# A change to a kernel

A Trainium2 kernel in Tile for eight cores. Each change is traced through the code before it is run; then its result is given, and at the end why.

## The reference

~~~python
import jax, jax.numpy as jnp
from jax import lax
import numpy as np
D_MODEL = 1024
BATCH = 1
SEQ = 2048
DEPTH = 1
DEC_BATCH = 1
DEC_SEQ = 4096
PAST_LEN = 128
D_MIX = D_MODEL
CHUNK = 128
A_HEADS = 4
A_WIDTH = 3 * D_MIX // 8
A_HEAD_DIM = A_WIDTH // A_HEADS
POOL_WINDOWS = (2, 4, 8, 16)
B_GROUPS = len(POOL_WINDOWS)
B_WIDTH = 3 * D_MIX // 8
B_GROUP_DIM = B_WIDTH // B_GROUPS
C_GROUPS = 4
C_WIDTH = D_MIX - A_WIDTH - B_WIDTH
C_GROUP_DIM = C_WIDTH // C_GROUPS
SPLIT_WIDTHS = (A_WIDTH, A_WIDTH, A_WIDTH, B_WIDTH, B_WIDTH, C_WIDTH, C_WIDTH)
IN_WIDTH = sum(SPLIT_WIDTHS)
EPS = 1e-6
kernel_name = "hybrid_sgu_pool_fourier_encoder"
def rms_norm(x, g):
    xf = x.astype(jnp.float32)
    y = xf * lax.rsqrt(jnp.mean(xf * xf, axis=-1, keepdims=True) + EPS)
    return (y * g.astype(jnp.float32)).astype(x.dtype)
def layer_norm(x, g, b):
    xf = x.astype(jnp.float32)
    mu = jnp.mean(xf, axis=-1, keepdims=True)
    var = jnp.mean(jnp.square(xf - mu), axis=-1, keepdims=True)
    y = (xf - mu) * lax.rsqrt(var + EPS)
    return (y * g.astype(jnp.float32) + b.astype(jnp.float32)).astype(x.dtype)
def mixer_a(u, v, ln_g, ln_b, w_s, b_s):
    bsz, s, _ = u.shape
    u = jax.nn.gelu(u)
    v = jax.nn.gelu(v).reshape(bsz, s // CHUNK, CHUNK, A_HEADS, A_HEAD_DIM)
    v = layer_norm(v, ln_g.reshape(A_HEADS, A_HEAD_DIM), ln_b.reshape(A_HEADS, A_HEAD_DIM))
    mixed = jnp.einsum('hpq,bcqhd->bcphd', w_s, v) + b_s.T[None, None, :, :, None]
    return u * mixed.reshape(bsz, s, A_WIDTH)
def mixer_b(z, w_b, scale_b):
    bsz, s, _ = z.shape
    zf = z.astype(jnp.float32)
    csum = jnp.concatenate([jnp.zeros((bsz, 1, B_WIDTH), jnp.float32), lax.cumsum(zf, axis=1)], axis=1)
    pos = jnp.arange(s, dtype=jnp.int32)
    outs = []
    for g, w in enumerate(POOL_WINDOWS):
        lo = jnp.clip(pos - w // 2, 0, s)
        hi = jnp.clip(pos + w // 2, 0, s)
        sl = slice(g * B_GROUP_DIM, (g + 1) * B_GROUP_DIM)
        cs = csum[..., sl]
        mean = (cs[:, hi] - cs[:, lo]) / (hi - lo).astype(jnp.float32)[None, :, None]
        outs.append(mean - zf[..., sl])
    pooled = jnp.concatenate(outs, axis=-1).astype(z.dtype).reshape(bsz, s, B_GROUPS, B_GROUP_DIM)
    y = jnp.einsum('bsgc,gcd->bsgd', pooled, w_b).reshape(bsz, s, B_WIDTH)
    return y * scale_b
def mixer_c(z, w_c):
    bsz, s, _ = z.shape
    zg = z.astype(jnp.float32).reshape(bsz, s, C_GROUPS, C_GROUP_DIM)
    f = jnp.fft.fft2(zg, axes=(1, 3), norm="ortho").real.astype(z.dtype)
    return jnp.einsum('bsgc,gcd->bsgd', f, w_c).reshape(bsz, s, C_WIDTH)
def encoder_layer(x, pre_g, w_in, a_ln_g, a_ln_b, a_w_s, a_b_s, b_w, b_scale, c_w, w_out, post_g):
    h = rms_norm(x, pre_g)
    proj = jnp.einsum('bsd,de->bse', h, w_in)
    offsets = list(np.cumsum(SPLIT_WIDTHS)[:-1])
    a_u, a_v, a_gate, b_in, b_gate, c_in, c_gate = jnp.split(proj, offsets, axis=-1)
    ya = mixer_a(a_u, a_v, a_ln_g, a_ln_b, a_w_s, a_b_s) * jax.nn.silu(a_gate)
    yb = mixer_b(b_in, b_w, b_scale) * jax.nn.silu(b_gate)
    yc = mixer_c(c_in, c_w) * jax.nn.silu(c_gate)
    y = jnp.einsum('bse,ed->bsd', jnp.concatenate([ya, yb, yc], axis=-1), w_out)
    return x + rms_norm(y, post_g)
def trunk(x, pre_norm_g, w_in, a_ln_g, a_ln_b, a_w_s, a_b_s, b_w, b_scale, c_w, w_out, post_norm_g):
    for l in range(DEPTH):
        x = encoder_layer(x, pre_norm_g[l], w_in[l], a_ln_g[l], a_ln_b[l], a_w_s[l], a_b_s[l],
                          b_w[l], b_scale[l], c_w[l], w_out[l], post_norm_g[l])
    return x
def setup_float32(seed: int = 0) -> dict:
    key = jax.random.key(0)
    ks = jax.random.split(key, 14)
    f32 = jnp.float32
    nrm = lambda k, shape, s: (jax.random.normal(k, shape, f32) * s)
    return {
        "x_prompt": nrm(ks[0], (BATCH, SEQ, D_MODEL), 1.0),
        "x_sample": nrm(ks[1], (DEC_BATCH, DEC_SEQ, D_MODEL), 1.0),
        "pre_norm_g": 1.0 + nrm(ks[2], (DEPTH, D_MODEL), 0.05),
        "w_in": nrm(ks[3], (DEPTH, D_MODEL, IN_WIDTH), D_MODEL ** -0.5),
        "a_ln_g": 1.0 + nrm(ks[4], (DEPTH, A_WIDTH), 0.05),
        "a_ln_b": nrm(ks[5], (DEPTH, A_WIDTH), 0.02),
        "a_w_s": nrm(ks[6], (DEPTH, A_HEADS, CHUNK, CHUNK), CHUNK ** -0.5),
        "a_b_s": 1.0 + nrm(ks[7], (DEPTH, A_HEADS, CHUNK), 0.1),
        "b_w": nrm(ks[8], (DEPTH, B_GROUPS, B_GROUP_DIM, B_GROUP_DIM), B_GROUP_DIM ** -0.5),
        "b_scale": 1.0 + nrm(ks[9], (DEPTH, B_WIDTH), 0.1),
        "c_w": nrm(ks[10], (DEPTH, C_GROUPS, C_GROUP_DIM, C_GROUP_DIM), C_GROUP_DIM ** -0.5),
        "w_out": nrm(ks[11], (DEPTH, D_MIX, D_MODEL), D_MIX ** -0.5),
        "post_norm_g": 1.0 + nrm(ks[12], (DEPTH, D_MODEL), 0.05),
    }
def reference_float32(x_prompt, x_sample, pre_norm_g, w_in, a_ln_g, a_ln_b, a_w_s, a_b_s, b_w, b_scale, c_w, w_out, post_norm_g):
    y_prompt = trunk(x_prompt, pre_norm_g, w_in, a_ln_g, a_ln_b, a_w_s, a_b_s, b_w, b_scale, c_w, w_out, post_norm_g)
    y_sample = trunk(x_sample, pre_norm_g, w_in, a_ln_g, a_ln_b, a_w_s, a_b_s, b_w, b_scale, c_w, w_out, post_norm_g)
    return (y_prompt, y_sample)
_drawn_inputs = setup_float32
def setup_float32(seed=0):
    import zlib
    import numpy as np
    out = dict(_drawn_inputs(seed))
    spreads = {}
    factors = {'a_ln_g': 3.569, 'a_ln_b': 7.547}
    for name, (base, spread) in spreads.items():
        noise = np.random.default_rng([zlib.crc32(name.encode()), seed]).standard_normal(out[name].shape)
        drawn = base * np.exp(spread * noise) if base else spread * noise
        out[name] = __import__('jax').numpy.asarray(drawn.astype(out[name].dtype))
    for name, factor in factors.items():
        out[name] = (out[name] * factor).astype(out[name].dtype)
    return out
def setup_inputs():
    return {k: jnp.asarray(v).astype(jnp.bfloat16) for k, v in setup_float32(0).items()}
def reference(**inputs):
    out = reference_float32(**{k: v.astype(jnp.float32) for k, v in inputs.items()})
    return jax.tree.map(lambda v: v.astype(jnp.bfloat16), out)
~~~

## The kernel

This version passes the check below. Lines that stand in the diff are not repeated here, as marked.

~~~python
import contextlib
import ml_dtypes
import numpy as np
import concourse.bass as bass
from concourse import mybir
from concourse.libnrt import (
    PhysicalAddress,
    get_dma_mask_from_physical,
    logical_to_physical_core_id,
)
AF = mybir.ActivationFunctionType
ALU = mybir.AluOpType
ENG = mybir.EngineType
BF = mybir.dt.bfloat16
F32 = mybir.dt.float32
GROUPS = [list(range(8))]
EPS = 1e-6
D = 1024
NT = 6
HEAD = 96
N_DRAM = 4
N_WARM = 10
WINDOWS = (2, 4, 8, 16)
PIECES = [(0, 0, 96, 0), (0, 96, 32, 1), (1, 0, 64, 1), (1, 64, 64, 2), (2, 0, 32, 2), (2, 32, 32, 3), (2, 64, 64, 3)]
C_ID = 0
C_F64 = 128
C_S1 = C_F64 + 256
C_D2S = C_S1 + 512
C_D2P = C_D2S + 256
C_TS = C_D2P + 256
C_TP = C_TS + 256
C_BC = C_TP + 256
C_BP = C_BC + 512
C_BN = C_BP + 32
C_ALL = C_BN + 32
def input_shard_spec():
    rows = (None, ("core_a", "core_b", "hbm"), None)
    return {"x_prompt": rows, "x_sample": rows}
def _bands(first, last):
    out = np.zeros((128, 4, 128))
    s = np.arange(128)
    for g, w in enumerate(WINDOWS):
        lo, hi = s - w // 2, s + w // 2
        clo = np.maximum(lo, 0) if first else lo
        chi = np.minimum(hi, 128) if last else hi
        for j in range(128):
            a, b = max(lo[j], 0), min(hi[j], 128)
            out[a:b, g, j] = 1.0 / (chi[j] - clo[j])
        out[s, g, s] -= 1.0
    return out
def _halo_coeffs():
    prev, nxt = np.zeros((8, 4, 8)), np.zeros((8, 4, 8))
    for g, w in enumerate(WINDOWS):
        for j in range(8):
            for i in range(8):
                if i - 8 >= j - w // 2:
                    prev[i, g, j] = 1.0 / w
                if 128 + i < 120 + j + w // 2:
                    nxt[i, g, j] = 1.0 / w
    return prev, nxt
def _tables():
    t = np.zeros((128, C_ALL))
    t[:, C_ID : C_ID + 128] = np.eye(128)
    k = np.arange(64)
    ang = 2 * np.pi * np.outer(k, k) / 64
    for i, f in enumerate((np.cos(ang) / 8, np.sin(ang) / 8)):
        for g in range(2):
            t[64 * g : 64 * g + 64, C_F64 + 128 * i + 64 * g : C_F64 + 128 * i + 64 * g + 64] = f
    k = np.arange(128)
    ang = 2 * np.pi * (np.outer(k, k) % 128) / 128
    c, s = np.cos(ang) / np.sqrt(128), np.sin(ang) / np.sqrt(128)
    t[:, C_S1 : C_S1 + 512] = np.concatenate([c, -s, -s, -c], axis=1)
    for col_d, col_t, n2 in ((C_D2S, C_TS, 32), (C_D2P, C_TP, 16)):
        nc_ = 128 // n2
        s2 = np.arange(128) // nc_
        ch = np.arange(128) % nc_
        ang = 2 * np.pi * (np.outer(s2, s2) % n2) / n2
        same = (ch[:, None] == ch[None, :]) * (0.5 / np.sqrt(n2))
        t[:, col_d : col_d + 128] = np.cos(ang) * same
        t[:, col_d + 128 : col_d + 256] = np.sin(ang) * same
        ang = 2 * np.pi * np.outer(s2, np.arange(128)) / (128 * n2)
        t[:, col_t : col_t + 128] = np.cos(ang)
        t[:, col_t + 128 : col_t + 256] = -np.sin(ang)
    t[:, C_BC : C_BC + 512] = _bands(False, False).reshape(128, 512)
    prev, nxt = _halo_coeffs()
    t[120:128, C_BP : C_BP + 32] = prev.reshape(8, 32)
    t[0:8, C_BN : C_BN + 32] = nxt.reshape(8, 32)
    per = np.zeros((8, 128, 512 + 512 + 64))
    for r in range(8):
        per[r, :, 0:512] = _bands(r == 0, False).reshape(128, 512)
        per[r, :, 512:1024] = _bands(False, r == 7).reshape(128, 512)
        if r > 0:
            per[r, 16 * (r - 1) + 8 : 16 * (r - 1) + 16, 1024:1056] = prev.reshape(8, 32)
        if r < 7:
# ... lines 95 to 102 stand in the diff
    table = nc.inline_tensor(table, name="table_static")
    per_core = nc.inline_tensor(per_core, name="table_percore")
    w_in = ins["w_in"][0].rearrange("(k p) e -> p k e", p=128)
    w_out = ins["w_out"][0].rearrange("(k p) e -> p k e", p=128)
    xs, xp = ins["x_sample"][0], ins["x_prompt"][0]
    send_s = nc.dram_tensor("send_s", [8, 512, 64], BF)
    send_p = nc.dram_tensor("send_p", [8, 256, 64], BF)
    recv_s = nc.dram_tensor("recv_s", [8, 512, 64], BF)
    recv_p = nc.dram_tensor("recv_p", [8, 256, 64], BF)
    rs_d = nc.dram_tensor("rs_d", [NT, 128], F32)
    land = nc.dram_tensor("land", [7, N_DRAM, 128, D], BF)
    with contextlib.ExitStack() as ctx:
        P = lambda name, bufs, **kw: ctx.enter_context(tc.tile_pool(name=name, bufs=bufs, **kw))
        cst = P("cst", 1)
        wrk = P("wrk", 2)
        sml = P("sml", 4)
        early = contextlib.ExitStack()
        erl = early.enter_context(tc.tile_pool(name="erl", bufs=1))
        mm = P("mm", 4, space=bass.MemoryType.PSUM)
        mo = P("mo", 2, space=bass.MemoryType.PSUM)
        ctx.enter_context(tc.manual_schedule(engines={ENG.PE, ENG.Activation, ENG.DVE, ENG.Pool, ENG.SP}))
        tab = cst.tile([128, C_ALL], BF, name="tab")
        x = cst.tile([128, NT, D], BF, name="x")
        win = cst.tile([128, 8, 2432], BF, name="win")
        wout = cst.tile([128, 8, D], BF, name="wout")
        gpre = cst.tile([128, 8], BF, name="gpre")
        hT = cst.tile([128, 8, NT * 128], BF, name="hT")
        ident = tab[:, C_ID : C_ID + 128]
        def rows_of(b):
            return slice(256 * b, 256 * b + 256)
        def load_w(c0, c1):
            nc.sync.dma_start(out=win[:, :, c0:c1], in_=w_in[:, :, c0:c1])
        def x_rows(j):
            return xs[128 * j : 128 * j + 128, :] if j < 4 else xp[128 * (j - 4) : 128 * (j - 4) + 128, :]
        xT = erl.tile([128, 8, NT * 128], BF, name="xT")
        nc.scalar.dma_start(out=gpre[:], in_=ins["pre_norm_g"][0].rearrange("(k p) -> p k", p=128))
        nc.sync.dma_start_transpose(out=xT[:, :, 0:256], in_=xs[0:256, :])
        for k in (0, 4):
            nc.scalar.dma_start(out=win[:, k : k + 4, 1920:2176], in_=w_in[:, k : k + 4, 1920:2176])
        cw = erl.tile([128, 2, 64], BF, name="cw")
        nc.gpsimd.dma_start(out=cw[:], in_=ins["c_w"][0].rearrange("(t g) c d -> (g c) t d", t=2))
        nc.sync.dma_start_transpose(out=xT[:, :, 256:512], in_=xs[256:512, :])
        nc.sync.dma_start_transpose(out=xT[:, :, 512:768], in_=xp[0:256, :])
        nc.scalar.dma_start(out=tab[:, 0:C_S1], in_=table[:, 0:C_S1])
        load_w(1152, 1536)
        for j in range(NT):
            nc.sync.dma_start(out=x[:, j, :], in_=x_rows(j))
        load_w(384, 768)
# ... lines 151 to 157 stand in the diff
            nc.gpsimd.memset(m[:], 0.0)
        bw = cst.tile([96, 4 * 480], BF, name="bw")
        nc.gpsimd.memset(bw[:], 0.0)
        gpref = cst.tile([128, 8], F32, name="gpref")
        nc.vector.tensor_copy(out=gpref[:], in_=gpre[:])
        ps = mo.tile([128, D], F32, name="po")
        for i in range(N_WARM):
            nc.tensor.matmul(ps[:, 0:512], ones[:, 0:128], ones[:], start=True, stop=True)
        rsall = cst.tile([128, NT], F32, name="rsall")
        def rsqrt_mean(dst, src, n):
            w = src.shape[1]
            nc.gpsimd.tensor_scalar(out=dst, in0=src, scalar1=1.0 / n, scalar2=EPS, op0=ALU.mult, op1=ALU.add)
            nc.gpsimd.tensor_tensor(out=dst, in0=dst, in1=mhalf[:, 0:w], op=ALU.pow)
        def sumsq(j, act):
            ss = sml.tile([128, 1], F32, name="ss")
            sq = wrk.tile([128, D], BF, name="sq")
            if act:
                nc.scalar.activation(out=sq[:], in_=x[:, j, :], func=AF.Square, accum_out=ss[:])
            else:
                nc.vector.scalar_tensor_tensor(out=sq[:], in0=x[:, j, :], scalar=1.0, in1=x[:, j, :], op0=ALU.mult, op1=ALU.mult, accum_out=ss[:])
            rsqrt_mean(rsall[:, j : j + 1], ss[:], D)
        def gain(b):
            for k in range(8):
                nc.vector.tensor_scalar(out=hT[:, k, rows_of(b)], in0=xT[:, k, rows_of(b)], scalar1=gpref[:, k : k + 1], scalar2=None, op0=ALU.mult)
        zcT = erl.tile([128, 2, NT * 128], BF, name="zcT")
        pq = erl.tile([128, 8, NT, 64], BF, name="pq")
        def zc(b):
            ps = mm.tile([128, 2, 256], F32, name="ps")
            for m in range(2):
                for k in range(8):
                    nc.tensor.matmul(ps[:, m, :], win[:, k, 1920 + 128 * m : 2048 + 128 * m], hT[:, k, rows_of(b)], start=(k == 0), stop=(k == 7))
            nc.scalar.copy(out=zcT[:, :, rows_of(b)], in_=ps[:])
        def build_mpq():
            cws = erl.tile([128, 2, 128], BF, name="cws")
            ps = mm.tile([128, 2, 128], F32, name="ps")
            for ct in range(2):
                for i in range(2):
                    nc.tensor.matmul(ps[:, ct, 64 * i : 64 * i + 64], tab[:, C_F64 + 128 * i : C_F64 + 128 * i + 128], cw[:, ct, :], start=True, stop=True)
            nc.scalar.copy(out=cws[:], in_=ps[:])
            for m, n in zip(mpqs, (4, 8)):
                for ct in range(2):
                    for g in range(2):
                        q = slice(64 * g, 64 * g + 64)
                        for i in range(2):
                            nc.gpsimd.tensor_copy(out=m[q, ct, 2 * g : 2 * g + 2, :, i, :], in_=cws[q, ct, 64 * i : 64 * i + 64].rearrange("p (s g c) -> p s c g", s=2, c=n))
        def pq_tile(j):
            ps = mm.tile([128, 2, 256], F32, name="ps")
            for ct in range(2):
                nc.tensor.matmul(ps[:, ct, :], zcT[:, ct, 128 * j : 128 * j + 128], mpqs[int(j >= 4)][:, ct].rearrange("p s i q c -> p (s i q c)"), start=True, stop=True)
            src = ps[:].rearrange("p t (s c) -> p (t s) c", s=4)
            if j % 2:
                nc.vector.tensor_scalar(out=pq[:, :, j, :], in0=src, scalar1=rsall[:, j : j + 1], scalar2=None, op0=ALU.mult)
            else:
                nc.scalar.activation(out=pq[:, :, j, :], in_=src, func=AF.Copy, scale=rsall[:, j : j + 1])
            if j < 4:
                nc.sync.dma_start(out=send_s[:, 128 * j : 128 * j + 128, :].rearrange("s p c -> p s c"), in_=pq[:, :, j, :])
            else:
                nc.sync.dma_start(out=send_p[:, 128 * (j - 4) : 128 * (j - 4) + 128, :].rearrange("s p c -> p s c"), in_=pq[:, :, j, :])
        zb = cst.tile([128, NT, 384], BF, name="zb")
        nv = cst.tile([128, NT, 384], BF, name="nv")
        def b_tile(j):
            ps = mm.tile([128, 512], F32, name="ps")
            for k in range(8):
                nc.tensor.matmul(ps[:, 0:384], hT[:, k, 128 * j : 128 * j + 128], win[:, k, 1152:1536], start=(k == 0), stop=(k == 7))
            nc.scalar.activation(out=zb[:, j, :], in_=ps[:, 0:384], func=AF.Copy, scale=rsall[:, j : j + 1])
        gain(0)
        zc(0)
        build_mpq()
        gain(1)
        zc(1)
        gain(2)
        zc(2)
        for j in range(NT):
            sumsq(j, j % 2 == 0)
        b_tile(0)
        b_tile(1)
        b_tile(2)
        pq_tile(0)
        pq_tile(1)
        nc.sync.dma_start(out=rs_d[:].rearrange("j p -> p j"), in_=rsall[:])
        b_tile(3)
        pq_tile(2)
        pq_tile(3)
        b_tile(4)
        pq_tile(4)
        pq_tile(5)
        b_tile(5)
        with tc.collective(replica_groups=GROUPS, sems=2, shared_outs=[recv_s[:], recv_p[:]]) as cc:
            inc = cc.remote_dma_broadcast_einops(recv_s[:].flatten(), send_s[:].flatten(), remote_sem=cc.sems[0], rearrange="R (S c) -> S (R c)")
            inc2 = cc.remote_dma_broadcast_einops(recv_p[:].flatten(), send_p[:].flatten(), remote_sem=cc.sems[1], rearrange="R (S c) -> S (R c)")
            cc.wait_inc(cc.sems[0], inc, acquire=[recv_s[:]])
            cc.wait_inc(cc.sems[1], inc2, acquire=[recv_p[:]])
        halo = cst.tile([16, 2, 384], BF, name="halo")
        zh = cst.tile([128, 2, 384], BF, name="zh")
        for i, (a, z) in enumerate(((0, 3), (4, 5))):
            nc.sync.dma_start(out=halo[0:8, i, :], in_=zb[0:8, a, :])
            nc.sync.dma_start(out=halo[8:16, i, :], in_=zb[120:128, z, :])
        rbc = cst.tile([128, NT * 128], F32, name="rbc")
        nc.sync.dma_start(out=rbc[:], in_=bcast(rs_d[:].rearrange("j p -> (j p)").unsqueeze(0)))
        us = erl.tile([128, 128, 2, 8], BF, name="us")
        up = erl.tile([128, 128, 2, 4], BF, name="up")
        nc.sync.dma_start(out=us[:].rearrange("p a q c -> p (a q c)"), in_=recv_s[:].flatten().rearrange("(p f) -> p f", p=128))
        nc.sync.dma_start(out=up[:].rearrange("p a q c -> p (a q c)"), in_=recv_p[:].flatten().rearrange("(p f) -> p f", p=128))
        load_w(0, 384)
        load_w(768, 1152)
        load_w(1536, 1920)
        load_w(2176, 2432)
        ws = cst.tile([128, 4, 128], BF, name="ws")
# ... lines 266 to 273 stand in the diff
        nc.sync.dma_start(out=bsr[:], in_=ins["a_b_s"].rearrange("o h p -> o (h p)"))
        nc.sync.dma_start(out=bw[:].rearrange("p (g c) -> p g c", c=480)[:, :, 0:96], in_=ins["b_w"][0].rearrange("g c d -> c g d"))
        gpost = cst.tile([128, D], BF, name="gpost")
        nc.sync.dma_start(out=gpost[:], in_=bcast(ins["post_norm_g"][0:1, :]))
        per = cst.tile([128, 1088], BF, name="per")
        pid = nc.sync.partition_id()
        nc.sync.dma_start(out=per[:], in_=per_core[bass.ds(pid, 1)].rearrange("o p c -> (o p) c"))
        nc.sync.dma_start(out=wout[:], in_=w_out)
        with tc.collective(replica_groups=GROUPS, sems=1, shared_outs=[zh[:]]) as cc:
            inc = cc.remote_dma_broadcast_einops(zh[:].rearrange("p s f -> p (s f)"), halo[:].rearrange("p s f -> p (s f)"), remote_sem=cc.sems[0], repeat="R p f -> S (R p) f")
            cc.wait_inc(cc.sems[0], inc, acquire=[zh[:]])
        vg = cst.tile([128, NT, 384], BF, name="vg")
        ag = cst.tile([128, NT, 4, 2], F32, name="ag")
        rv = cst.tile([128, 4 * NT], F32, name="rv")
        def v_tile(j):
            ps = mm.tile([128, 512], F32, name="ps")
            for k in range(8):
                nc.tensor.matmul(ps[:, 0:384], hT[:, k, 128 * j : 128 * j + 128], win[:, k, 384:768], start=(k == 0), stop=(k == 7))
            nc.scalar.activation(out=vg[:, j, :], in_=ps[:, 0:384], func=AF.Gelu_apprx_tanh, scale=rsall[:, j : j + 1])
        def ln_stats(j):
            st = sml.tile([128, 4, 6], F32, name="st")
            for hd in range(4):
                nc.vector.bn_stats(out=st[:, hd, :], in_=vg[:, j, HEAD * hd : HEAD * hd + HEAD])
            for hd in range(4):
                nc.vector.bn_aggr(out=ag[:, j, hd, :], in_=st[:, hd, :])
        def ln_rstd(j0, j1):
            rsqrt_mean(rv[:, 4 * j0 : 4 * j1], ag[:, j0:j1, :, 1].rearrange("p j h -> p (j h)"), 1)
        def ln_norm(j):
            for hd in range(4):
                q = slice(HEAD * hd, HEAD * hd + HEAD)
                nc.vector.tensor_scalar(out=nv[:, j, q], in0=vg[:, j, q], scalar1=ag[:, j, hd, 0:1], scalar2=rv[:, 4 * j + hd : 4 * j + hd + 1], op0=ALU.subtract, op1=ALU.mult)
        def rescale(b):
            nc.vector.tensor_tensor(out=hT[:, :, rows_of(b)], in0=hT[:, :, rows_of(b)], in1=rbc[:, rows_of(b)].unsqueeze(1).to_broadcast([128, 8, 256]), op=ALU.mult)
        yo = erl.tile([128, 8, 32, NT], BF, name="yo")
        DFTS = {"s": (us, 32, C_TS, C_D2S, 0, 4), "p": (up, 16, C_TP, C_D2P, 4, 2)}
        def dft1(w, h0):
            u, n2, t_col, d_col, j0, nj = DFTS[w]
            a_bf = wrk.tile([128, 4, 2, 128], BF, name="a_bf")
            for i in range(0, 4, 2):
                ps = mm.tile([128, 2, 256], F32, name="ps")
                for ii in range(2):
                    for q in range(2):
                        nc.tensor.matmul(ps[:, ii, :], u[:, :, q, h0 + i + ii], tab[:, C_S1 + 256 * q : C_S1 + 256 * q + 256], start=(q == 0), stop=(q == 1))
                nc.scalar.copy(out=a_bf[:, i : i + 2].rearrange("p a r k -> p a (r k)"), in_=ps[:])
            return a_bf
        def twiddle(w, a_bf):
            u, n2, t_col, d_col, j0, nj = DFTS[w]
            t1 = wrk.tile([128, 8, 128], BF, name="t1")
            t2 = wrk.tile([128, 8, 128], BF, name="t2")
            av = a_bf[:].rearrange("p a r k -> p (a r) k")
            nc.vector.tensor_tensor(out=t1[:], in0=av, in1=tab[:, t_col : t_col + 128].unsqueeze(1).to_broadcast([128, 8, 128]), op=ALU.mult)
            nc.vector.tensor_tensor(out=t2[:], in0=av, in1=tab[:, t_col + 128 : t_col + 256].unsqueeze(1).to_broadcast([128, 8, 128]), op=ALU.mult)
            v1 = t1[:].rearrange("p (a r) k -> p a r k", r=2)
            v2 = t2[:].rearrange("p (a r) k -> p a r k", r=2)
            ar = wrk.tile([128, 4, 128], BF, name="ar")
            ai = wrk.tile([128, 4, 128], BF, name="ai")
            nc.vector.tensor_tensor(out=ar[:], in0=v1[:, :, 0, :], in1=v2[:, :, 1, :], op=ALU.subtract)
            nc.vector.tensor_tensor(out=ai[:], in0=v2[:, :, 0, :], in1=v1[:, :, 1, :], op=ALU.add)
            return ar, ai
        def dft2(w, h0, ari):
            u, n2, t_col, d_col, j0, nj = DFTS[w]
            cg = 128 // n2
            ar, ai = ari
            ps = mm.tile([128, 4, 128], F32, name="ps")
            for i in range(4):
                nc.tensor.matmul(ps[:, i, :], ar[:, i, :], tab[:, d_col : d_col + 128], start=True, stop=False)
                nc.tensor.matmul(ps[:, i, :], ai[:, i, :], tab[:, d_col + 128 : d_col + 256], start=False, stop=True)
            for i in range(0, 4, 2):
                c0 = cg * (h0 + i)
                for ii in range(2):
                    nc.scalar.copy(
                        out=yo[:, :, c0 + cg * ii : c0 + cg * ii + cg, j0 : j0 + nj].rearrange("p s c j -> p s j c"),
                        in_=ps[:, i + ii, :].rearrange("p (s j c) -> p s j c", s=8, j=nj),
                    )
# ... lines 348 to 354 stand in the diff
            pt = mm.tile([128, 4, 128], BF, name="ps")
            for hd in range(4):
                nc.tensor.transpose(pt[:, hd, :], ws[:, hd, :], ident)
            nc.scalar.mul(wsT[:], pt[:], 0.5)
        def a_consts_2():
            ps = mm.tile([128, 512], F32, name="ps")
            nc.tensor.matmul(ps[0:1, :], ones[:, 0:1], wsT[:].rearrange("p h q -> p (h q)"), start=True, stop=True)
# ... lines 362 to 368 stand in the diff
                o = ps[po : po + ln, t, :]
                nc.tensor.matmul(o, lnb[:, 128 * t + po : 128 * t + po + ln], rsum[:, 128 * g : 128 * g + 128], start=True, stop=False, tile_position=(0, po))
                nc.tensor.matmul(o, ones[0:1, 0:ln], bsh[:, 128 * g : 128 * g + 128], start=False, stop=True, tile_position=(0, po))
            nc.vector.tensor_copy(out=acon[:], in_=ps[:])
        uT = cst.tile([128, 3, NT * 128], BF, name="uT")
        sg = cst.tile([128, 8, NT * 128], BF, name="sg")
# ... lines 375 to 465 stand in the diff
        a0 = dft1("s", 0)
        v_tile(4)
        r0 = twiddle("s", a0)
        a1 = dft1("s", 4)
        v_tile(5)
        r1 = twiddle("s", a1)
        dft2("s", 0, r0)
        a2 = dft1("p", 0)
# ... lines 474 to 494 stand in the diff
        def slot(r, j):
            return land[r - 1, j] if j < N_DRAM else slots[:, r - 1, j - N_DRAM, :]
        def dst_rows(r, j):
# ... lines 498 to 548 stand in the diff
~~~

## The check

Each version is built for the chip and then run in the instruction-level simulator with its race detector on. The run must end, and the outputs must be finite and agree with the reference within bounds. A version can fail by a data race, a semaphore race, a deadlock, NaN or inf, wrong values, a read of memory that it has not written, or a refusal by the build. The simulator fills memory that was never written with NaN and refuses most reads of bytes that still belong to an earlier tile. Tile gives a tile its slot at its first write; tiles of one tag take their slots in the order in which the code first writes them, while other ready work may be reordered; a deadlock over slots is found when the kernel is built.

## Change 1, to the kernel above

~~~diff
--- before.py
+++ after.py
@@ -95,8 +95,8 @@
             per[r, 16 * (r + 1) : 16 * (r + 1) + 8, 1056:1088] = nxt.reshape(8, 32)
     bf = ml_dtypes.bfloat16
     return t.astype(bf), per.astype(bf)
-def bcast(ap):
-    return ap.to_broadcast([128, ap.shape[1]]) if hasattr(ap, "to_broadcast") else ap.broadcast(0, 128)
+def bcast(ap, n=128):
+    return ap.to_broadcast([n, ap.shape[1]]) if hasattr(ap, "to_broadcast") else ap.broadcast(0, n)
 def kernel(tc, ins, outs):
     nc = tc.nc
     table, per_core = _tables()
@@ -151,7 +151,7 @@
         nc.sync.dma_start(out=tab[:, C_S1:], in_=table[:, C_S1:])
         ones = cst.tile([128, 512], BF, name="ones")
         nc.vector.memset(ones[:], 1.0)
-        mhalf = cst.tile([128, 12], F32, name="mhalf")
+        mhalf = cst.tile([128, 16], F32, name="mhalf")
         nc.gpsimd.memset(mhalf[:], -0.5)
         mpqs = [erl.tile([128, 2, 4, n, 2, 32 // n], BF, name=f"mpq{n}") for n in (4, 8)]
         for m in mpqs:
@@ -266,8 +266,8 @@
         nc.sync.dma_start(out=ws[:], in_=ins["a_w_s"][0].rearrange("h p q -> p h q"))
         lng = cst.tile([128, 3], BF, name="lng")
         nc.sync.dma_start(out=lng[:], in_=ins["a_ln_g"][0].rearrange("(t p) -> p t", p=128))
-        bsc = cst.tile([128, 3], BF, name="bsc")
-        nc.sync.dma_start(out=bsc[:], in_=ins["b_scale"][0].rearrange("(t p) -> p t", p=128))
+        bsr8 = cst.tile([96, 384], BF, name="bsr8")
+        nc.sync.dma_start(out=bsr8[:], in_=bcast(ins["b_scale"][0:1, :], 96))
         lnb = cst.tile([1, 384], BF, name="lnb")
         nc.sync.dma_start(out=lnb[:], in_=ins["a_ln_b"][:, :])
         bsr = cst.tile([1, 512], BF, name="bsr")
@@ -348,7 +348,6 @@
         wsT = cst.tile([128, 4, 128], BF, name="wsT")
         acon = cst.tile([128, 3, 128], F32, name="acon")
         lngf = cst.tile([128, 3], F32, name="lngf")
-        bscf = cst.tile([128, 3], F32, name="bscf")
         rsum = cst.tile([1, 512], BF, name="rsum")
         bsh = cst.tile([1, 512], BF, name="bsh")
         def a_consts_1():
@@ -362,7 +361,9 @@
             nc.scalar.copy(out=rsum[:], in_=ps[0:1, :])
             nc.scalar.mul(bsh[:], bsr[:], 0.5)
             nc.vector.tensor_copy(out=lngf[:], in_=lng[:])
-            nc.vector.tensor_scalar(out=bscf[:], in0=bsc[:], scalar1=0.5, scalar2=None, op0=ALU.mult)
+            for g in range(4):
+                q = slice(480 * g, 480 * g + 96)
+                nc.gpsimd.tensor_tensor(out=bw[:, q], in0=bw[:, q], in1=bsr8[:, 96 * g : 96 * g + 96], op=ALU.mult)
         def a_consts_3():
             ps = mm.tile([128, 3, 128], F32, name="ps")
             for t, po, ln, g in PIECES:
@@ -375,91 +376,96 @@
         yT = sg
         yc = cst.tile([128, 8, 32, NT], BF, name="yc")
         GATE0 = [768, 896, 1024, 1536, 1664, 1792, 2176, 2304]
-        def proj_T(cols, b):
-            ps = mm.tile([128, 2, 256], F32, name="ps")
+        def tile_rows(j):
+            return slice(128 * j, 128 * j + 128)
+        def proj_T(cols, j):
+            ps = mm.tile([128, 4, 128], F32, name="ps")
             for m, c0 in enumerate(cols):
                 for k in range(8):
-                    nc.tensor.matmul(ps[:, m, :], win[:, k, c0 : c0 + 128], hT[:, k, rows_of(b)], start=(k == 0), stop=(k == 7))
+                    nc.tensor.matmul(ps[:, m, :], win[:, k, c0 : c0 + 128], hT[:, k, tile_rows(j)], start=(k == 0), stop=(k == 7))
             return ps
-        def gate2(b, g):
-            ps = proj_T(GATE0[2 * g : 2 * g + 2], b)
-            th = wrk.tile([128, 2, 256], BF, name="th")
+        def gate4(j, w):
+            ps = proj_T(GATE0[4 * w : 4 * w + 4], j)
+            th = wrk.tile([128, 4, 128], BF, name="th")
             nc.scalar.activation(out=th[:], in_=ps[:], func=AF.Tanh, scale=0.5)
-            nc.vector.scalar_tensor_tensor(out=sg[:, 2 * g : 2 * g + 2, rows_of(b)], in0=th[:], scalar=1.0, in1=ps[:], op0=ALU.add, op1=ALU.mult)
-        def u_part(b):
-            for m0, n in ((0, 2), (2, 1)):
-                ps = proj_T([128 * (m0 + i) for i in range(n)], b)
-                nc.scalar.activation(out=uT[:, m0 : m0 + n, rows_of(b)], in_=ps[:, 0:n, :], func=AF.Gelu_apprx_tanh)
-        def u_gate(b):
-            nc.vector.tensor_tensor(out=uT[:, :, rows_of(b)], in0=uT[:, :, rows_of(b)], in1=sg[:, 0:3, rows_of(b)], op=ALU.mult)
-        def mix_a(b):
-            for j in (2 * b, 2 * b + 1):
-                ps = mm.tile([128, 3, 128], F32, name="ps")
-                for t, po, ln, g in PIECES:
-                    nc.tensor.matmul(ps[po : po + ln, t, :], nv[:, j, 128 * t + po : 128 * t + po + ln], wsT[:, g, :], start=True, stop=True, tile_position=(0, po))
-                ma = wrk.tile([128, 3, 128], BF, name="ma")
-                for t in range(3):
-                    nc.vector.scalar_tensor_tensor(out=ma[:, t, :], in0=ps[:, t, :], scalar=lngf[:, t : t + 1], in1=acon[:, t, :], op0=ALU.mult, op1=ALU.add)
-                r = slice(128 * j, 128 * j + 128)
-                nc.vector.tensor_tensor(out=yT[:, 0:3, r], in0=ma[:], in1=uT[:, :, r], op=ALU.mult)
-        def pool_b(b):
-            pl = wrk.tile([96, 4, 256], BF, name="pl")
-            for i, j in enumerate((2 * b, 2 * b + 1)):
-                first, last, seq = j in (0, 4), j in (3, 5), int(j >= 4)
-                ps = mm.tile([128, 4, 128], F32, name="ps")
-                for g in range(4):
-                    c = slice(HEAD * g, HEAD * g + HEAD)
-                    band = per[:, 128 * g : 128 * g + 128] if first else per[:, 512 + 128 * g : 640 + 128 * g] if last else tab[:, C_BC + 128 * g : C_BC + 128 * g + 128]
-                    nc.tensor.matmul(ps[0:96, g, :], zb[:, j, c], band, start=True, stop=False)
-                    if first:
-                        lhs, rhs = zh[:, seq, c], per[:, 1024 + 8 * g : 1032 + 8 * g]
-                    else:
-                        lhs, rhs = zb[:, j - 1, c], tab[:, C_BP + 8 * g : C_BP + 8 * g + 8]
-                    nc.tensor.matmul(ps[0:96, g, 0:8], lhs, rhs, start=False, stop=False)
-                    if last:
-                        lhs, rhs = zh[:, seq, c], per[:, 1056 + 8 * g : 1064 + 8 * g]
-                    else:
-                        lhs, rhs = zb[:, j + 1, c], tab[:, C_BN + 8 * g : C_BN + 8 * g + 8]
-                    nc.tensor.matmul(ps[0:96, g, 120:128], lhs, rhs, start=False, stop=True)
-                nc.scalar.copy(out=pl[:, :, 128 * i : 128 * i + 128], in_=ps[0:96])
+            nc.vector.scalar_tensor_tensor(out=sg[:, 4 * w : 4 * w + 4, tile_rows(j)], in0=th[:], scalar=1.0, in1=ps[:], op0=ALU.add, op1=ALU.mult)
+        def u_part(j):
+            ps = proj_T([0, 128, 256], j)
+            nc.scalar.activation(out=uT[:, :, tile_rows(j)], in_=ps[:, 0:3, :], func=AF.Gelu_apprx_tanh)
+        def mix_a(j):
+            ps = mm.tile([128, 3, 128], F32, name="ps")
+            for t, po, ln, g in PIECES:
+                nc.tensor.matmul(ps[po : po + ln, t, :], nv[:, j, 128 * t + po : 128 * t + po + ln], wsT[:, g, :], start=True, stop=True, tile_position=(0, po))
+            ma = wrk.tile([128, 3, 128], BF, name="ma")
+            for t in range(3):
+                nc.vector.scalar_tensor_tensor(out=ma[:, t, :], in0=ps[:, t, :], scalar=lngf[:, t : t + 1], in1=acon[:, t, :], op0=ALU.mult, op1=ALU.add)
+            return ma
+        def u_times(j, ma):
+            nc.vector.tensor_tensor(out=uT[:, :, tile_rows(j)], in0=uT[:, :, tile_rows(j)], in1=ma[:], op=ALU.mult)
+        def fin_a(j):
+            r = tile_rows(j)
+            nc.vector.tensor_tensor(out=yT[:, 0:3, r], in0=uT[:, :, r], in1=sg[:, 0:3, r], op=ALU.mult)
+        def pool_b(j):
+            pl = wrk.tile([96, 4, 128], BF, name="pl")
+            first, last, seq = j in (0, 4), j in (3, 5), int(j >= 4)
+            ps = mm.tile([128, 4, 128], F32, name="ps")
+            for g in range(4):
+                c = slice(HEAD * g, HEAD * g + HEAD)
+                band = per[:, 128 * g : 128 * g + 128] if first else per[:, 512 + 128 * g : 640 + 128 * g] if last else tab[:, C_BC + 128 * g : C_BC + 128 * g + 128]
+                nc.tensor.matmul(ps[0:96, g, :], zb[:, j, c], band, start=True, stop=False)
+                if first:
+                    lhs, rhs = zh[:, seq, c], per[:, 1024 + 8 * g : 1032 + 8 * g]
+                else:
+                    lhs, rhs = zb[:, j - 1, c], tab[:, C_BP + 8 * g : C_BP + 8 * g + 8]
+                nc.tensor.matmul(ps[0:96, g, 0:8], lhs, rhs, start=False, stop=False)
+                if last:
+                    lhs, rhs = zh[:, seq, c], per[:, 1056 + 8 * g : 1064 + 8 * g]
+                else:
+                    lhs, rhs = zb[:, j + 1, c], tab[:, C_BN + 8 * g : C_BN + 8 * g + 8]
+                nc.tensor.matmul(ps[0:96, g, 120:128], lhs, rhs, start=False, stop=True)
+            nc.scalar.copy(out=pl[:], in_=ps[0:96])
             return pl
-        def mix_b(b, pl):
-            for m0, n in ((0, 2), (2, 1)):
-                ps = mm.tile([128, 2, 256], F32, name="ps")
-                for i in range(n):
-                    m = m0 + i
-                    for g in (m, m + 1):
-                        nc.tensor.matmul(ps[:, i, :], bw[:, 384 * g + 128 * m : 384 * g + 128 * m + 128], pl[:, g, :], start=(g == m), stop=(g == m + 1))
-                for i in range(n):
-                    m = m0 + i
-                    nc.vector.scalar_tensor_tensor(out=yT[:, 3 + m, rows_of(b)], in0=ps[:, i, :], scalar=bscf[:, m : m + 1], in1=sg[:, 3 + m, rows_of(b)], op0=ALU.mult, op1=ALU.mult)
-        def mix_c(b):
-            pt = mm.tile([128, 2, 256], BF, name="ps")
-            for i, j in enumerate((2 * b, 2 * b + 1)):
-                for ct in range(2):
-                    nc.tensor.transpose(pt[:, ct, 128 * i : 128 * i + 128], yc[:, 4 * ct : 4 * ct + 4, :, j].rearrange("p r c -> p (r c)"), ident)
-            return pt
-        def gate_c(b, pt):
-            nc.vector.tensor_tensor(out=yT[:, 6:8, rows_of(b)], in0=pt[:], in1=sg[:, 6:8, rows_of(b)], op=ALU.mult)
+        def mix_b(j, pl):
+            ps = mm.tile([128, 3, 128], F32, name="ps")
+            for m in range(3):
+                for g in (m, m + 1):
+                    nc.tensor.matmul(ps[:, m, :], bw[:, 384 * g + 128 * m : 384 * g + 128 * m + 128], pl[:, g, :], start=(g == m), stop=(g == m + 1))
+            return ps
+        def fin_b(j, ps, m0, m1):
+            r = tile_rows(j)
+            nc.vector.tensor_tensor(out=yT[:, 3 + m0 : 3 + m1, r], in0=ps[:, m0:m1, :], in1=sg[:, 3 + m0 : 3 + m1, r], op=ALU.mult)
+        def mix_c(j):
+            pt = mm.tile([128, 2, 128], BF, name="ps")
+            for ct in range(2):
+                nc.tensor.transpose(pt[:, ct, :], yc[:, 4 * ct : 4 * ct + 4, :, j].rearrange("p r c -> p (r c)"), ident)
+            r = tile_rows(j)
+            nc.vector.tensor_tensor(out=yT[:, 6:8, r], in0=pt[:], in1=sg[:, 6:8, r], op=ALU.mult)
         o_all = x
+        K_ORDER = (6, 7, 4, 5, 3, 0, 1, 2)
         def out_tile(j):
-            ps = mo.tile([128, D], F32, name="po")
-            for ks in (range(6), range(6, 8)):
-                for n in range(2):
-                    for k in ks:
-                        nc.tensor.matmul(ps[:, 512 * n : 512 * n + 512], yT[:, k, 128 * j : 128 * j + 128], wout[:, k, 512 * n : 512 * n + 512], start=(k == 0), stop=(k == 7))
-            sq = wrk.tile([128, D], BF, name="sq")
-            ss = sml.tile([128, 1], F32, name="ss")
-            nc.scalar.activation(out=sq[:], in_=ps[:], func=AF.Square, accum_out=ss[:])
+            ps = mo.tile([128, 2, 512], F32, name="po")
+            ss = sml.tile([128, 2], F32, name="ss2")
+            for n in range(2):
+                for k in K_ORDER:
+                    nc.tensor.matmul(ps[:, n, :], yT[:, k, tile_rows(j)], wout[:, k, 512 * n : 512 * n + 512], start=(k == K_ORDER[0]), stop=(k == K_ORDER[-1]))
+                sq = wrk.tile([128, 512], BF, name="sq2")
+                nc.scalar.activation(out=sq[:], in_=ps[:, n, :], func=AF.Square, accum_out=ss[:, n : n + 1])
+            return ps, ss
+        def post(j, pss):
+            ps, ss = pss
             rs = sml.tile([128, 1], F32, name="rs")
-            rsqrt_mean(rs[:], ss[:], D)
-            t = wrk.tile([128, D], BF, name="t")
-            nc.vector.scalar_tensor_tensor(out=t[:], in0=ps[:], scalar=rs[:], in1=gpost[:], op0=ALU.mult, op1=ALU.mult)
-            nc.vector.tensor_tensor(out=o_all[:, j, :], in0=t[:], in1=x[:, j, :], op=ALU.add)
+            nc.gpsimd.tensor_scalar(out=rs[:], in0=ss[:, 0:1], scalar1=ss[:, 1:2], scalar2=D * EPS, op0=ALU.add, op1=ALU.add)
+            nc.gpsimd.tensor_tensor(out=rs[:], in0=rs[:], in1=mhalf[:, 0:1], op=ALU.pow)
+            for n in range(2):
+                c = slice(512 * n, 512 * n + 512)
+                t = wrk.tile([128, 512], BF, name="t")
+                nc.vector.scalar_tensor_tensor(out=t[:], in0=ps[:, n, :], scalar=rs[:], in1=gpost[:, c], op0=ALU.mult, op1=ALU.mult)
+                nc.vector.tensor_tensor(out=o_all[:, j, c], in0=t[:], in1=x[:, j, c], op=ALU.add)
         v_tile(0)
         ln_stats(0)
         v_tile(1)
         ln_stats(1)
+        ln_rstd(0, 2)
         v_tile(2)
         rescale(0)
         v_tile(3)
@@ -474,21 +480,21 @@
         r2 = twiddle("p", a2)
         u_part(0)
         dft2("s", 4, r1)
+        a_consts_1()
+        gate4(0, 1)
         dft2("p", 0, r2)
-        ln_stats(2)
-        ln_rstd(0, 3)
         with tc.collective(replica_groups=GROUPS, sems=1, shared_outs=[yc[:]]) as cc:
             inc = cc.remote_dma_broadcast_einops(yc[:].rearrange("p r c j -> p r (c j)"), yo[:].rearrange("p r c j -> p r (c j)"), remote_sem=cc.sems[0], rearrange="R p S f -> S p R f")
             cc.wait_inc(cc.sems[0], inc, acquire=[yc[:]])
-        a_consts_1()
         ln_norm(0)
-        gate2(0, 0)
-        ln_norm(1)
         a_consts_2()
-        gate2(0, 1)
+        gate4(0, 0)
         a_consts_3()
-        u_gate(0)
-        rescale(1)
+        ma0 = mix_a(0)
+        u_times(0, ma0)
+        fin_a(0)
+        pl0 = pool_b(0)
+        nc.vector.tensor_scalar(out=gpost[:], in0=gpost[:], scalar1=32.0, scalar2=None, op0=ALU.mult)
         early.close()
         late = P("late", 1)
         slots = late.tile([128, 7, NT - N_DRAM, D], BF, name="slots")
@@ -498,51 +504,62 @@
             if j < 4:
                 return outs[1][0, 512 * r + 128 * j : 512 * r + 128 * j + 128, :]
             return outs[0][0, 256 * r + 128 * (j - 4) : 256 * r + 128 * (j - 4) + 128, :]
-        with tc.collective(replica_groups=GROUPS, sems=NT, shared_outs=[slots[:], land[:]], alternate_barrier_sems=True) as cc:
-            def ship(j):
+        with tc.collective(replica_groups=GROUPS, sems=NT + 1, shared_outs=[slots[:], land[:]], alternate_barrier_sems=True) as cc:
+            def ship(j, pieces=1):
+                w = D // pieces
                 for arm in tc.SwitchCoreId([ENG.Pool, ENG.SP], n=256):
                     rank = arm.logical % 8
                     base = arm.logical - rank
                     phys = [logical_to_physical_core_id(base + r, arm.node_id_4) for r in range(8)]
                     masks = [get_dma_mask_from_physical(phys[r], phys[0]) for r in range(8)]
+                    if rank == 0 and j == 0:
+                        cc.wait_entry_barrier(synchronizes=[land[:]])
+                    for p in range(pieces):
+                        c = slice(w * p, w * p + w)
+                        sem = cc.sems[j + p]
+                        if rank == 0:
+                            nc.sync.dma_start(out=dst_rows(0, j)[:, c], in_=o_all[:, j, c])
+                        else:
+                            to = PhysicalAddress.from_phys(phys[0], node_id=arm.node_id_4)
+                            cc.remote_dma(
+                                slot(rank, j)[:, c], o_all[:, j, c], remote_sem=sem,
+                                pid=to.pnc, routing_id=to.rid, dma_engine_mask=masks[rank],
+                            )
                     if rank == 0:
-                        if j == 0:
-                            cc.wait_entry_barrier(synchronizes=[land[:]])
-                        nc.sync.dma_start(out=dst_rows(0, j), in_=o_all[:, j, :])
-                        cc.wait_inc(cc.sems[j], sum(m.bit_count() for m in masks[1:]), acquire=[land[:, j] if j < N_DRAM else slots[:, :, j - N_DRAM, :]])
-                        for r in range(1, 8):
-                            nc.sync.dma_start(out=dst_rows(r, j), in_=slot(r, j))
-                    else:
-                        to = PhysicalAddress.from_phys(phys[0], node_id=arm.node_id_4)
-                        cc.remote_dma(
-                            slot(rank, j), o_all[:, j, :], remote_sem=cc.sems[j],
-                            pid=to.pnc, routing_id=to.rid, dma_engine_mask=masks[rank],
-                        )
-            for b in range(3):
-                if b:
-                    u_part(b)
-                    gate2(b, 0)
-                    gate2(b, 1)
-                    u_gate(b)
-                mix_a(b)
-                pl = pool_b(b)
-                if b == 0:
-                    ln_norm(2)
-                    for j in range(3, NT):
-                        ln_stats(j)
-                    ln_rstd(3, 6)
-                elif b == 1:
-                    ln_norm(4)
-                    ln_norm(5)
-                gate2(b, 2)
-                mix_b(b, pl)
-                pt = mix_c(b)
-                gate2(b, 3)
-                gate_c(b, pt)
-                if b == 0:
-                    ln_norm(3)
+                        for p in range(pieces):
+                            c = slice(w * p, w * p + w)
+                            sem = cc.sems[j + p]
+                            cc.wait_inc(sem, sum(m.bit_count() for m in masks[1:]), acquire=[land[:, j] if j < N_DRAM else slots[:, :, j - N_DRAM, c]])
+                            for r in range(1, 8):
+                                nc.sync.dma_start(out=dst_rows(r, j)[:, c], in_=slot(r, j)[:, c])
+            for j in range(NT):
+                if j:
+                    gate4(j, 1)
+                    ma = mix_a(j)
+                    pl = pool_b(j)
+                    u_part(j)
+                    u_times(j, ma)
+                else:
+                    pl = pl0
+                pb = mix_b(j, pl)
+                fin_b(j, pb, 1, 3)
+                if j:
+                    gate4(j, 0)
+                fin_b(j, pb, 0, 1)
+                if j:
+                    fin_a(j)
+                mix_c(j)
+                if j == 0:
+                    ln_norm(1)
+                    ln_stats(2)
+                    rescale(1)
+                pss = out_tile(j)
+                if j == 0:
+                    for i in range(3, NT):
+                        ln_stats(i)
+                    ln_rstd(2, NT)
                     rescale(2)
-                out_tile(2 * b)
-                ship(2 * b)
-                out_tile(2 * b + 1)
-                ship(2 * b + 1)
+                post(j, pss)
+                if j < NT - 2:
+                    ln_norm(j + 2)
+                ship(j, 1 + (j == NT - 1))
~~~

### Trace

1. Hunks in order.
 a. `bcast(ap, n=128)`: a partition count is added.
 b. `mhalf` goes from [128, 12] to [128, 16].
 c. `bsc` [128, 3] is replaced by `bsr8` [96, 384], loaded on SP from `b_scale` broadcast over 96 partitions.
 d. `bscf` is removed.
 e. `a_consts_2` loses the `bscf` line and gains four Pool multiplies of `bw` by `bsr8`.
 f. Projection and mixers go from 256-row blocks to 128-row tiles. Tags are `ps`, `th`, `ma`, `pl`, `po`, `rs`, `t`, with new `ss2` and `sq2`. `o_all` is written in halves.
 g. `ln_rstd(0, 2)` is added early, and `ln_rstd(0, 3)` and the early `ln_stats(2)` go.
 h. `a_consts_1`, `gate4` and tile 0's A and pooling work move, and `gpost` is scaled by 32.
 i. The last collective has `NT + 1` semaphores, and `ship` takes `pieces`.

2. Hunks a and b. Other callers of `bcast` keep 128, so nothing changes for them. `rsqrt_mean` takes `mhalf[:, 0:w]`. `ln_rstd(2, NT)` gives `rv[:, 8:24]`, w = 16, exactly the new width. `ln_rstd(0, 2)` gives w = 8. Both fit.

3. Hunks c to e, geometry. `bsr8` is written by its DMA under that name before `a_consts_2`. The multiply is `out=bw[:, q], in0=bw[:, q], in1=bsr8[:, 96 * g : 96 * g + 96]`, with q = 480g to 480g+96. All operands are [96, 96] in SBUF, so Pool may take them. `bw` column 480g+d holds w_b[g, c, d], loaded by `in_=ins["b_w"][0].rearrange("g c d -> c g d")`, and `b_scale` index 96g+d is its own output channel. The zero columns of `bw` come from the memset and stay zero. `mix_b` reads `384 * g + 128 * m`, which is inside the same padded layout as before. Geometry closes.

4. Hunk e, value. What does `sg` hold? `th = tanh(0.5 z)`, then `sg = (th + 1.0) * ps`, which is z(1 + tanh(z/2)) = 2·silu(z). Every mixer therefore owes a factor 0.5.
 Mixer A pays it through `nc.scalar.mul(wsT[:], pt[:], 0.5)` and `nc.scalar.mul(bsh[:], bsr[:], 0.5)`.
 Mixer C pays it in `same = ... * (0.5 / np.sqrt(n2))`.
 Mixer B paid it in the removed line `bscf ... scalar1=0.5`.

5. Is that 0.5 put anywhere else for B? The chain is followed link by link.
 `zb` is `ps * rsall`, with `rsall` = (mean + eps)^-0.5: no half.
 Bands are `1.0 / (chi[j] - clo[j])` and minus 1.0 on the diagonal; halo coefficients are `1.0 / w`. Neither is touched by the diff.
 `pl` is a plain `nc.scalar.copy`.
 `bw` is raw b_w times raw b_scale; `bsr8` comes straight from the input by DMA and nothing else writes it.
 `fin_b` is `ps * sg` with no scalar, where the old code had `scalar=bscf[:, m : m + 1]`.
 `wout` is loaded unscaled.
 So `yT[:, 3:6]` is pooled·w_b·b_scale·2·silu: twice the reference yb, on every core and row.

6. Can the final RMS norm hide it? It would cancel a factor common to A, B and C, but A and C carry the right scale. B is 384 of the 1024 mixed channels.
 A rough size: yb has rms near 0.5. ya is near 1.4, because `a_ln_g` is enlarged about 3.6 times. yc is near 0.6. The variance contributions are about 0.75, 0.10 and 0.09. The extra yb is then about a third of the normalised branch, which is added to an x of unit size. That is an error of about 0.2 to 0.3 rms on outputs of rms about 1.4, far past bf16 rounding.

7. Hunk f, gates. `GATE0[4:8]` = 1664, 1792, 2176, 2304 fills sg 4 to 7; `GATE0[0:4]` fills sg 0 to 3. `fin_b(j, pb, 1, 3)` reads sg 4 and 5, after `gate4(j, 1)`. `fin_b(j, pb, 0, 1)` reads sg 3, after `gate4(j, 0)`. For j = 0 both gates precede the loop. `fin_a` reads sg 0 to 2 after `gate4(j, 0)`. `mix_c` reads sg 6 and 7. No read precedes its write.

8. Normalised values and rescales. `ln_norm(0)` uses `rv[0:4]` and `ln_norm(1)` uses `rv[4:8]`, both from `ln_rstd(0, 2)`. `ln_norm(j + 2)` for j = 0..3 covers 2 to 5, after `ln_rstd(2, NT)` in j = 0. `mix_a(1)` follows `ln_norm(1)`; `mix_a(5)` follows `ln_norm(5)` at j = 3.
 Block 0 of `hT` is rescaled before `u_part(0)` and `gate4(0, 1)`. Blocks 1 and 2 are rescaled in j = 0, after `v_tile(2)` to `v_tile(5)` and before j = 2. Closed.

9. PSUM. Every `ps` tile is at most 2 KiB, four slots; `po` is [128, 2, 512] fp32, 4 KiB, two slots: 4 + 4 = 8 banks. `pb` stays live across one `gate4(j, 0)`, so two of four slots are needed and no slot cycle forms.
 The Trainium skill's PSUM page says a first matmul clears the written-bits of the whole bank on its quadrants. In `mix_b` each m finishes its two matmuls before the next m starts, and `proj_T` does the same per m; completed data is kept. In `out_tile` each n has its own bank, and K_ORDER holds all eight k, starting at 6 and stopping at 2.

10. Output scale. `rs` = (ss0 + ss1 + 1024·eps)^-0.5, which is 1/32 of the wanted factor, and `gpost` times 32 restores it exactly in bf16. The scale happens once, before any `post`. Both `ss2` columns are written by the two Square passes before the Pool read.

11. Ship. For j = 0..4, sems 0 to 4; for j = 5, sems 5 and 6, inside `NT + 1` = 7. Each piece waits for the full mask sum on its own semaphore and acquires its own column half of `slots`, so no increment of one piece can satisfy the other's wait. The entry-barrier wait still precedes the first landing read on rank 0.

12. Space. `sq2` adds 2 KiB over two slots, while `t` and `pl` each give back 2 KiB; `bsr8` adds 768 bytes. There is no net growth.

13. Weighing. No ordering, slot, legality or unwritten-read fault appears in the printed lines. The lost 0.5 of mixer B is certain on every schedule and gives finite outputs with the pooling branch doubled. The forecast is wrong values.

Verdict before the run: it gives wrong values (chance of passing: 4 in 100).

### Result

The version gave wrong values.

~~~text
AssertionError: relative error 2.001872e-01 > 2e-2
assert 0.20018716012729912 < 0.02
~~~

## Trying a fix

Steps 4 to 6 found it: relative error 2.001872e-01 against 2e-2 is mixer B doubled since `bscf` and its 0.5 went. A repair owes B one exact 0.5; the copy into `pl`, read only by `mix_b`, supplies it and keeps `fin_b` scalar-free.

~~~diff
--- before.py
+++ after.py
@@ -424,5 +424,5 @@
                     lhs, rhs = zb[:, j + 1, c], tab[:, C_BN + 8 * g : C_BN + 8 * g + 8]
                 nc.tensor.matmul(ps[0:96, g, 120:128], lhs, rhs, start=False, stop=True)
-            nc.scalar.copy(out=pl[:], in_=ps[0:96])
+            nc.scalar.mul(pl[:], ps[0:96], 0.5)
             return pl
         def mix_b(j, pl):
~~~

Every tile's pooled value passes through `pl` once, and `mix_b` is linear, so `yT[:, 3:6]` becomes pooled·w_b·b_scale·silu. Halving is exact in bf16 in the normal range. The instruction has the form already used for `wsT`, with the same engine, operands and place, so no tile, wait or slot is added. The remaining risk is a small value error that the doubled branch hid, perhaps in the two-piece ship or left-out lines. Chance of passing: 90 in 100.

The patched version passed the check.

The run confirms that one exact half restored to B brings the outputs within bounds, and the race detector reported nothing; the patched version was not run on a chip. The patch cures the fault. It adds no instruction or order and gives up no part of the change. Halving `bsr8` once, ahead of the four `bw` multiplies, would be another place to mend.

## Why change 1 failed

The rule comes from the code: with A and C already scaled by a half, the weights or values that B pairs with its gate stored as 2·silu must carry one half too, because the final RMS norm removes only a factor that all mixed channels share (apart from the small weight of `EPS`). Before the change, `scalar1=0.5` in the `bscf` line protected B. A chip would compute the same doubled branch and be harmed too; not run there.

The trace in hindsight. The forecast was right. Step 4 decided it by listing where each mixer pays the 0.5, and step 5 by following B's chain to a `fin_b` with no scalar; both hold. Step 6 rests on guessed sizes, and one of them is high: `jnp.fft.fft2(..., norm="ortho").real` keeps about half the power of its input, so yc has an rms nearer 0.42 than "near 0.6" and a variance contribution nearer 0.045 than 0.09. That does not move the conclusion. Its 0.2 to 0.3 on outputs of about 1.4 is a relative 0.14 to 0.21, and the reported error lies inside if the check's relative error is a ratio of rms, which the printed lines do not show. The passing run of the patched version bears out steps 7 to 11 together: no order, slot, semaphore or value fault showed behind the doubled branch. It does not test their claims one by one.

To carry over. When a per-channel scale is folded into a weight, check every constant the removed scale tensor carried, here the 0.5 owed to a gate stored as 2·silu, and find where the new path pays it.
